# A change to a kernel

A Trainium2 kernel in Tile for eight cores. Each change is traced through the code before it is run; then its result is given, and at the end why.

## The inputs

From the reference program:

~~~python
D_MODEL = 1024
BATCH = 1
SEQ = 256
DEPTH = 2
GRID_W = 64
N_MIXERS = 2
NORM_EPS = 1e-6
ROPE_THETA = 10000.0
RET_HEADS = 4
RET_DK = 256
RET_DV = 512
RET_QK = RET_HEADS * RET_DK
RET_V = RET_HEADS * RET_DV
RET_CHUNK = 128
ATT_HEADS = 8
ATT_KV_HEADS = 2
ATT_HD = 128
ATT_GROUP = ATT_HEADS // ATT_KV_HEADS
ATT_Q = ATT_HEADS * ATT_HD
ATT_KV = ATT_KV_HEADS * ATT_HD
Q_BLOCK = 128
D_FF = 2816
N_EXPERTS = 8
TOP_K = 2
D_FF_EXPERT = 3584
kernel_name = 'hybrid_retention_gqa_moe_adaln_encoder'
_drawn_inputs = setup_float32
def setup_float32(seed: int = 0) -> dict:
    key = jax.random.key(0)
    ks = iter(jax.random.split(key, 40))
    D = D_MODEL
    def nrm(shape, scale):
        return jax.random.normal(next(ks), shape, jnp.float32) * scale
    def gain(n):
        return 1.0 + nrm((n,), 0.02)
    a = 5.0 + jnp.arange(RET_HEADS, dtype=jnp.float32)
    base_logit = jnp.log(2.0 ** a - 1.0)
    inp = {}
    inp['x'] = nrm((BATCH, SEQ, D), 1.0)
    inp['c'] = nrm((BATCH, D), 1.0)
    inp['l0_ada_w'] = nrm((D, 6 * D), 0.5 * D ** -0.5)
    inp['l0_ada_b'] = nrm((6 * D,), 0.01)
    inp['l0_norm1_g'] = gain(D)
    inp['l0_norm2_g'] = gain(D)
    inp['l0_ret_w_in'] = nrm((D, 2 * RET_QK + 2 * RET_V), D ** -0.5)
    inp['l0_ret_decay_logit'] = base_logit[None, :] + nrm((2, RET_HEADS), 0.01)
    inp['l0_ret_gn_g'] = gain(RET_V)
    inp['l0_ret_w_out'] = nrm((RET_V, D), RET_V ** -0.5)
    inp['l0_ffn_w_gate'] = nrm((D, D_FF), D ** -0.5)
    inp['l0_ffn_w_up'] = nrm((D, D_FF), D ** -0.5)
    inp['l0_ffn_w_down'] = nrm((D_FF, D), D_FF ** -0.5)
    inp['l1_ada_w'] = nrm((D, 6 * D), 0.5 * D ** -0.5)
    inp['l1_ada_b'] = nrm((6 * D,), 0.01)
    inp['l1_norm1_g'] = gain(D)
    inp['l1_norm2_g'] = gain(D)
    inp['l1_attn_w_qkv'] = nrm((D, ATT_Q + 2 * ATT_KV), D ** -0.5)
    inp['l1_attn_q_norm_g'] = gain(ATT_HD)
    inp['l1_attn_k_norm_g'] = gain(ATT_HD)
    inp['l1_attn_w_out'] = nrm((ATT_Q, D), ATT_Q ** -0.5)
    inp['l1_moe_w_router'] = nrm((D, N_EXPERTS), D ** -0.5)
    inp['l1_moe_b_router'] = nrm((N_EXPERTS,), 0.01)
    inp['l1_moe_w_gate'] = nrm((N_EXPERTS, D, D_FF_EXPERT), D ** -0.5)
    inp['l1_moe_w_up'] = nrm((N_EXPERTS, D, D_FF_EXPERT), D ** -0.5)
    inp['l1_moe_w_down'] = nrm((N_EXPERTS, D_FF_EXPERT, D), D_FF_EXPERT ** -0.5)
    inp['final_ada_w'] = nrm((D, 2 * D), 0.5 * D ** -0.5)
    inp['final_ada_b'] = nrm((2 * D,), 0.01)
    inp['final_norm_g'] = gain(D)
    return inp
def setup_float32(seed=0):
    import zlib
    import numpy as np
    out = dict(_drawn_inputs(seed))
    spreads = {}
    factors = {'l0_ada_b': 3.97,
     'l0_norm1_g': 5.802,
     'l0_norm2_g': 5.995,
     'l0_ret_gn_g': 6.686,
     'l1_ada_b': 4.733,
     'l1_norm1_g': 8.0,
     'l1_norm2_g': 18.632,
     'l1_attn_q_norm_g': 8.0,
     'l1_attn_k_norm_g': 8.0,
     'l1_moe_b_router': 29.209,
     'final_ada_b': 4.39,
     'final_norm_g': 7.756}
    for name, (base, spread) in spreads.items():
        noise = np.random.default_rng([zlib.crc32(name.encode()), seed]).standard_normal(out[name].shape)
        drawn = base * np.exp(spread * noise) if base else spread * noise
        out[name] = jnp.asarray(drawn.astype(out[name].dtype))
    for name, factor in factors.items():
        out[name] = (out[name] * factor).astype(out[name].dtype)
    return out
def setup_inputs():
    return {k: jnp.asarray(v).astype(jnp.bfloat16) for k, v in setup_float32(0).items()}
~~~

## The kernel

This version passes the check below. Parts that the changes do not touch are left out, as marked.

~~~python
import ml_dtypes
import numpy as np
from concourse import bass, mybir
BF = mybir.dt.bfloat16
F32 = mybir.dt.float32
F16 = mybir.dt.float16
I32 = mybir.dt.int32
ACT = mybir.ActivationFunctionType
ALU = mybir.AluOpType
AX = mybir.AxisListType
ENG = mybir.EngineType
EPS = 1e-6
ALL8 = ("core_a", "core_b", "hbm")
QUAD = ("core_a", "core_b")
def input_shard_spec():
    return {
        "l0_ada_w": (None, ALL8),
        "l0_ada_b": (ALL8,),
        "l1_ada_w": (None, ALL8),
        "l1_ada_b": (ALL8,),
        "final_ada_w": (None, ALL8),
        "final_ada_b": (ALL8,),
# ... lines 23 to 32 left out
def _tables():
    seq = 256
    row = np.repeat(np.arange(4, dtype=np.float32), 64)
    col = np.tile(np.arange(64, dtype=np.float32), 4)
    def axial(dim):
        half = dim // 2
        q = half // 2
        fr = 10000.0 ** (-np.arange(0, q, dtype=np.float32) * 2.0 / half)
        c, s = [], []
        for pos in (row, col):
            ang = pos[:, None] * fr[None, :]
            c += [np.cos(ang), np.cos(ang)]
            s += [-np.sin(ang), np.sin(ang)]
        return np.concatenate(c, 1), np.concatenate(s, 1)
    def tm(a):
        return a.reshape(2, 128, -1).transpose(1, 0, 2).reshape(128, -1)
    cr, sr = axial(256)
# ... lines 50 to 54 left out
    mb = (i < j).astype(np.float32) / 16.0
    ident = np.eye(128, dtype=np.float32)
    tri = (np.arange(128)[:, None] < np.arange(128)[None, :]).astype(np.float32)
    c0 = np.concatenate([ident, tri], 1)
    c1 = np.concatenate([tm(cr), tm(sr), tm(absd), tm(mf), tm(mb)], 1)
    ca32 = np.concatenate([tm(ca), tm(sa)], 1).astype(np.float32)
    iota = np.tile(np.arange(1, 257, dtype=np.float16)[None, :], (128, 1))
    bf = ml_dtypes.bfloat16
    return c0.astype(bf), c1.astype(np.float16), ca32, iota
def kernel(tc, ins, outs):
    nc = tc.nc
    out = outs[0]
    V, S, P, G, D = nc.vector, nc.scalar, nc.tensor, nc.gpsimd, nc.sync
# ... lines 68 to 70 left out
    ca_d = nc.inline_tensor(ca_np, name="catab")
    io_d = nc.inline_tensor(iota_np, name="iotatab")
    SLOT = 14336
    NSLOT = 7
    with tc.sbuf_pool(name="main", bufs=1) as pool:
        cur = [0]
        def at(off, shape, dt, name):
            return pool.tile(shape, dt, name=name, tag=name, offset=off)
        def size(shape, dt):
            n = int(np.prod(shape[1:])) * {BF: 2, F16: 2, F32: 4, I32: 4}[dt]
            return (n + 31) // 32 * 32
        class Region:
            def __init__(self, lo, hi):
                self.lo = self.p = lo
                self.hi = hi
            def t(self, shape, dt, name):
                o = self.p
                self.p += size(shape, dt)
                assert self.p <= self.hi, (name, self.p, self.hi)
                return at(o, shape, dt, name)
            def sub(self, n):
                o = self.p
                self.p += n
                assert self.p <= self.hi, (self.p, self.hi)
                return Region(o, o + n)
        root = Region(0, 207 * 1024)
        per = root.sub(17664)
        rem = root.sub(34 * 1024)
        tmpA = root.sub(17920)
        wdnr = root.sub(6144)
        ring = root.sub(SLOT * NSLOT)
        c0 = per.t([128, 256], BF, "c0")
        ident = c0[:, 0:128]
        tri = c0[:, 128:256]
        ident16 = per.t([128, 128], F16, "ident16")
        onesm = per.t([128, 128], BF, "onesm")
        ones1 = per.t([128, 128], BF, "ones1")
        iota = per.t([128, 256], F16, "iota")
        catab = per.t([128, 2, 2, 128], F32, "catab")
# ... lines 110 to 113 left out
        pay1 = per.t([128, 8], F32, "pay1")
        flat1 = per.t([128, 64], F32, "flat1")
        vrow = per.t([64, 128], BF, "vrow")
        vrow0 = per.t([16, 128], BF, "vrow0")
# ... lines 118 to 129 left out
        shfB = per.t([128, 1024], F32, "shfB")
# ... lines 131 to 135 left out
        grow = per.t([128, 4, 128], F32, "grow")
        r16 = per.t([128, 2], F32, "r16")
        x3t = per.t([128, 2, 128], F32, "x3t")
        bgu = per.t([128, 6], F32, "bgu")
        epsr = per.t([128, 1], F32, "epsr")
        wzero = per.t([128, 512], BF, "wzero")
        stz = per.t([128, 16], F32, "stz")
        m0AG = rem.t([128, 8, 6], F32, "m0AG")
        m1AG = rem.t([128, 8, 8], F32, "m1AG")
        gnAG = rem.t([128, 8, 16], F32, "gnAG")
        xx_lo = rem.p
        x1AG = rem.t([128, 8, 256], F16, "x1AG")
        x2AG = rem.t([128, 8, 256], F16, "x2AG")
        oAG = rem.t([128, 8, 256], F16, "oAG")
        x3AG = rem.t([128, 8, 156], F32, "x3AG")
        rxM = rem.t([128, 8, 256], BF, "rxM")
        uAG = rem.t([128, 8, 132], F32, "uAG")
        z1AG = rem.t([128, 8, 256], F16, "z1AG")
        f1AG = rem.t([128, 8, 256], F16, "f1AG")
        slot = [Region(ring.lo + i * SLOT, ring.lo + (i + 1) * SLOT) for i in range(NSLOT)]
        order = [2, 5, 6, 0, 3, 4, 1]
        mid = Region(slot[3].lo, slot[4].hi)
        last = Region(slot[5].lo, slot[6].hi)
        shared = [m0AG, m1AG, gnAG, z1AG, x1AG, f1AG, x2AG, oAG, x3AG, rxM, uAG]
        sp = D.partition_id()
        dvp = V.partition_id()
        acp = S.partition_id()
        gate = [None]
        def load(out, in_, **kw):
            d = D.dma_start(out=out, in_=in_, **kw)
            if gate[0] is not None:
                tc.add_manual_dep(d.ins, gate[0].ins.name, mybir.DependencyInfo(mybir.DependencyClass.Sync, mybir.DependencyReason.DATA), reason="gate")
                gate[0] = None
        def act_table(n):
            S.add_instruction(mybir.InstLoadActFuncSet(name=nc.get_next_instruction_name(), act_func_set_id=n, ins=[], outs=[]))
        xin = tmpA.t([128, 2, 1024], BF, "xin")
# ... lines 172 to 185 left out
        wdn = at(wdnr.lo, [128, 3, 1024], BF, "wdn")
        def col(ap, lo, n):
            return ap[:, bass.ds(lo, n)].rearrange("(k p) c -> p k c", p=128)
        man = tc.manual_schedule(engines={ENG.SP, ENG.PE, ENG.DVE, ENG.Activation, ENG.Pool})
        man.__enter__()
        act_table(6)
        S.dma_start(out=cT[:], in_=ins["c"].rearrange("o (p k) -> p (o k)", p=128))
        vlist = {"l0_norm2_g": (0, 8), "l1_norm1_g": (8, 8), "l1_norm2_g": (16, 8), "final_norm_g": (24, 8), "l1_ada_b": (32, 6), "final_ada_b": (38, 2), "l0_ret_gn_g": (40, 2)}
        def vload(q, n):
            o, c = vlist[n]
            q.dma_start(out=vrow[o:o + c], in_=ins[n].rearrange("(i p) -> i p", p=128))
        S.dma_start(out=c0[:], in_=c0_d[:, :])
        S.dma_start(out=vrow0[0:8], in_=ins["l0_norm1_g"].rearrange("(i p) -> i p", p=128))
        S.dma_start(out=vrow0[8:14], in_=ins["l0_ada_b"].rearrange("(i p) -> i p", p=128))
# ... lines 200 to 205 left out
        def load_win(i):
            load(win[:, :, i * 256:(i + 1) * 256], col(ins["l0_ret_w_in"], wbase[i], 256))
# ... lines 208 to 217 left out
        with tc.collective(replica_groups=[list(range(8))], shared_outs=[t[:] for t in shared], sems=len(shared)) as cc:
            sem_of = {id(t): cc.sems[i] for i, t in enumerate(shared)}
            def gather(dst, src):
                s = sem_of[id(dst)]
                inc = cc.remote_dma_broadcast_einops(dst[:], src, remote_sem=s, repeat="R p f -> S p R f")
                cc.wait_inc(s, inc, acquire=[dst[:]])
            def alltoall(dst, src):
                s = sem_of[id(dst)]
                inc = cc.remote_dma_broadcast_einops(dst[:], src, remote_sem=s, rearrange="R p S f -> S p R f")
                cc.wait_inc(s, inc, acquire=[dst[:]])
            def rsq(dst, src, scale=None):
                S.activation(out=dst, in_=src, func=ACT.Ln, scale=1.0 if scale is None else scale, bias=epsr[0:dst.shape[0], :])
                S.activation(out=dst, in_=dst, func=ACT.Exp, scale=-0.5)
            def sigm(t):
                S.activation(out=t, in_=t, func=ACT.Exp, scale=-1.0)
                S.activation(out=t, in_=t, func=ACT.Ln, bias=1.0)
                S.activation(out=t, in_=t, func=ACT.Exp, scale=-1.0)
            wt = {}
            todo = [(i, k) for i in range(12) for k in range(0, 8, 2)]
            def moe_load(n):
                for i, k in todo[:n]:
                    e, m = divmod(i, 3)
                    if (e, m) not in wt:
                        wt[e, m] = at(slot[order[i % NSLOT]].lo, [128, 8, 896] if m < 2 else [128, 7, 1024], BF, f"w{i}")
                    src = ins[("l1_moe_w_gate", "l1_moe_w_up", "l1_moe_w_down")[m]][e].rearrange("(k p) c -> p k c", p=128)
                    hi = min(k + 2, 8 if m < 2 else 7)
                    load(wt[e, m][:, k:hi], src[:, k:hi])
                del todo[:n]
            with tc.psum_pool(name="psA", bufs=8) as ps, tc.sbuf_pool(name="small", bufs=2) as sm:
                def pt(shape, dt=F32, name="ps"):
                    return ps.tile(shape, dt, name=name, tag="ps")
                def warm(n):
                    pw_ = pt([128, 512], name="pwarm")
                    for _ in range(n):
                        P.matmul(pw_[:], lhsT=wzero[:, 0:128], rhs=wzero[:], start=True, stop=True)
                ssx = sm.tile([128, 2], F32, name="ssx")
                rsx = sm.tile([128, 2], F32, name="rsx")
# ... lines 255 to 274 left out
                def matvec(dst, w, bias, n):
                    pm = pt([128, 8], name="pm")
                    for i in range(n):
                        for k in range(8):
                            P.matmul(pm[:, i:i + 1], lhsT=w[:, k, i * 128:(i + 1) * 128], rhs=cA[:, k:k + 1], start=k == 0, stop=k == 7)
                    return V.tensor_tensor(out=dst, in0=pm[:, 0:n], in1=bias, op=ALU.add)
# ... lines 281 to 298 left out
                DT = sm.tile([128, 512], F32, name="DT", bufs=1)
                DB = sm.tile([128, 512], F32, name="DB", bufs=1, tag="DB")
# ... lines 301 to 315 left out
                def vmm(dst, c, t):
                    for k in range(8):
                        P.matmul(dst[:, t], lhsT=hT[:, k, t * 128:(t + 1) * 128], rhs=win[:, k, c:c + 256], start=k == 0, stop=k == 7)
# ... lines 319 to 323 left out
                vsb = sm.tile([128, 2, 256], F16, name="vsb", tag="gt")
                for t in range(2):
                    t1 = sm.tile([128, 2, 256], F32, name="t1", bufs=1, tag="t1")
                    t2 = sm.tile([128, 2, 256], F32, name="t2", bufs=1, tag="t2")
                    qr = sm.tile([128, 2, 256], F16, name="qr")
# ... lines 329 to 343 left out
                sd = sm.tile([128, 2, 256], F16, name="sd", tag="ut")
# ... lines 345 to 363 left out
                xg_ = sm.tile([128, 2, 256], F32, name="xg_", bufs=1, tag="t1")
                V.tensor_scalar(out=xg_[:], in0=pg[:], scalar1=-80.0, scalar2=None, op0=ALU.max)
                sg = sm.tile([128, 2, 256], F32, name="sg", bufs=1)
# ... lines 367 to 375 left out
                gpair = sm.tile([128, 2, 16], F32, name="gpair", bufs=1)
                V.tensor_copy(gpair[:], gnAG[:, bass.ds((dvp // 2) * 2, 2), :])
                mv = sm.tile([128, 2, 2], F32, name="mv", bufs=1)
                rgn = sm.tile([128, 2], F32, name="rgn", bufs=1)
                nmr = sm.tile([128, 1], F32, name="nmr", bufs=1)
                zt = sm.tile([128, 2, 256], F16, name="zt", tag="qk")
                yn = sm.tile([128, 2, 256], F32, name="yn", bufs=1, tag="t2")
                gst = sm.tile([128, 2, 2, 6], F32, name="gst", bufs=1)
# ... lines 384 to 392 left out
                zT = [sm.tile([128, 256], F16, name=f"zT{c}", tag="av", bufs=3) for c in range(2)]
# ... lines 394 to 401 left out
                def spread(dst, pieces, buf):
                    for i, p_ in enumerate(pieces):
                        S.copy(out=buf[:, 2 * i], in_=p_[:, 0])
                        last_ = V.tensor_copy(buf[:, 2 * i + 1], p_[:, 1])
                    alltoall(dst, buf[:])
                    gate[0] = last_
                def collect(src):
                    p_ = pt([128, 256], name="pc")
                    for r in range(8):
                        P.matmul(p_[:], lhsT=ident16[:], rhs=src[:, r], start=r == 0, stop=r == 7)
                    return p_
# ... lines 413 to 440 left out
                def resid(dst, src, gate_, pm):
                    last_inst[0] = V.scalar_tensor_tensor(out=dst, in0=pm, scalar=gate_, in1=src, op0=ALU.mult, op1=ALU.add)
                last_inst = [None]
                pc = collect(z1AG)
                xb = sm.tile([128, 256], F16, name="xb")
# ... lines 446 to 460 left out
                def squares(src, dst):
                    for k4 in range(4):
                        if k4 % 2 == 0:
                            S.activation(out=dst[:, 2 * k4:2 * k4 + 2], in_=src[:, 2 * k4:2 * k4 + 2], func=ACT.Square)
                        else:
                            V.tensor_tensor(out=dst[:, 2 * k4:2 * k4 + 2], in0=src[:, 2 * k4:2 * k4 + 2], in1=src[:, 2 * k4:2 * k4 + 2], op=ALU.mult)
                sq = at(tmpA.lo, [128, 8, 256], BF, "sq")
                squares(x1AG, sq)
                rb = sm.tile([128, 256], F32, name="rb", bufs=1)
# ... lines 470 to 484 left out
                for c, (a, b) in enumerate(fch):
                    w = b - a
                    gu = sm.tile([128, 2, 256], F32, name="gu", tag="gu")
                    eg = sm.tile([128, 256], F32, name="eg")
                    av = sm.tile([128, 256], F16, name="av", bufs=3)
# ... lines 490 to 510 left out
                bq = sm.tile([128, 256], F32, name="bq", bufs=1, tag="sg")
# ... lines 512 to 517 left out
                bv = sm.tile([128, 1], F32, name="bv", bufs=1)
# ... lines 519 to 523 left out
                gC = sm.tile([128, 2, 2, 128], F32, name="gC", bufs=1, tag="t1")
                gS = sm.tile([128, 2, 2, 128], F32, name="gS", bufs=1, tag="t2")
                def half(ap, r):
                    return ap.rearrange("p a (h r f) -> p a h r f", h=2, r=2)[:, :, :, r]
                for t in range(2):
                    G.tensor_tensor(out=gC[:, t], in0=qg[:], in1=catab[:, 0, t].unsqueeze(1).broadcast_to([128, 2, 128]), op=ALU.mult)
                    for pr in range(2):
                        G.tensor_tensor(out=half(gS[:, t], pr), in0=half(qg[:], 1 - pr), in1=catab[:, 1, t].rearrange("p (h r f) -> p h r f", h=2, r=2)[:, :, pr].unsqueeze(1).broadcast_to([128, 2, 2, 32]), op=ALU.mult)
                warm(2)
                pc2 = collect(f1AG)
                xb2 = sm.tile([128, 256], F16, name="xb")
                resid(xb2[:], x1T[:], mods0[:, 5:6], pc2[:])
# ... lines 536 to 540 left out
                load(brow[:], ins["l1_moe_b_router"][:].partition_broadcast(128))
                moe_load(7)
                resid(x2T[:], x1T[:], mods0[:, 5:6], pc2[:])
                warm(6)
                isc = float(128 ** -0.5)
                sq2 = at(tmpA.lo, [128, 8, 256], BF, "sq2")
                squares(x2AG, sq2)
                pq = []
                pr_ = pt([128, 2], name="pr_")
                for t in range(2):
                    p_ = pt([128, 384], name="pq")
                    for k in range(8):
                        P.matmul(p_[:], lhsT=x2AG[:, k, t * 128:(t + 1) * 128], rhs=wqs[:, k], start=k == 0, stop=k == 7)
                    pq.append(p_)
                    if t == 0:
                        for t_ in range(2):
                            for k in range(8):
                                P.matmul(pr_[:, t_:t_ + 1], lhsT=sq2[:, k, t_ * 128:(t_ + 1) * 128], rhs=onesm[:, 0:1], start=k == 0, stop=k == 7)
                r2 = sm.tile([128, 2], F32, name="r2", bufs=1)
                rsq(r2[:], pr_[:])
                qTk = sm.tile([128, 2, 256], F16, name="qTk", tag="qr")
                vt = sm.tile([128, 2, 128], F16, name="vt", bufs=1)
                rq = sm.tile([128, 2, 2], F32, name="rq", bufs=1)
                ssq = sm.tile([128, 2, 2], F32, name="ssq", bufs=1)
                qn = [sm.tile([128, 2, 128], F16, name="qn") for _ in range(2)]
                scq = sm.tile([128, 128], F32, name="scq", bufs=1)
                qks, u1s, u2s = [], [], []
                for t in range(2):
                    qk = sm.tile([128, 2, 128], F32, name="qk")
                    V.scalar_tensor_tensor(out=qk[:].rearrange("p a d -> p (a d)"), in0=pq[t][:, 0:256], scalar=r2[:, t:t + 1], in1=bq[:], op0=ALU.mult, op1=ALU.add)
                    qks.append(qk)
                for t in range(2):
# ... lines 573 to 576 left out
                    u1 = sm.tile([128, 2, 128], F32, name="u1", tag="gt")
                    u2 = sm.tile([128, 2, 128], F32, name="u2", tag="ut")
# ... lines 579 to 588 left out
                rqs = sm.tile([128, 2], F32, name="rqs", bufs=1)
                V.tensor_scalar(out=rqs[:], in0=rq[:, :, 0], scalar1=isc, scalar2=None, op0=ALU.mult)
                pTs = sm.tile([128, 2, 256], F16, name="pTs", tag="qr")
                ppt = [pt([128, 256], F16, name="ppt") for _ in range(2)]
                mx = sm.tile([128, 2], F32, name="mx", bufs=1)
                sme = sm.tile([128, 2], F32, name="sme", bufs=1)
# ... lines 595 to 600 left out
                for it in range(2):
                    V.reduce_max(out=mx[:, it:it + 1], in_=pss_[it][:], axis=AX.X)
                    V.scalar_tensor_tensor(out=mx[:, it:it + 1], in0=mx[:, it:it + 1], scalar=-1.0, in1=rqs[:, it:it + 1], op0=ALU.mult, op1=ALU.mult)
                    pe_ = sm.tile([128, 256], F32, name="pe_", tag="gt")
# ... lines 605 to 608 left out
                for it in range(2):
                    V.reciprocal(out=sme[:, it:it + 1], in_=sme[:, it:it + 1])
                    pn = sm.tile([128, 256], F16, name="pn")
# ... lines 612 to 619 left out
                ob = sm.tile([128, 256], F16, name="ob", bufs=1)
# ... lines 621 to 625 left out
                x3p = sm.tile([128, 156], F32, name="x3p", bufs=1)
# ... lines 627 to 631 left out
                for i, c in enumerate((mods1[:, 2:3], mods1[:, 5:6], own5[:, 4:5], own5[:, 3:4])):
                    dg = sm.tile([128, 128], F16, name="dg")
# ... lines 634 to 639 left out
                x2t = sm.tile([128, 2, 128], F32, name="x2t", bufs=1)
# ... lines 641 to 649 left out
                xb3 = sm.tile([128, 256], F16, name="xb")
# ... lines 651 to 653 left out
                for t in range(2):
                    P.matmul(plg[:, t], lhsT=xb3[:, t * 128:(t + 1) * 128], rhs=wrs[:], start=True, stop=True)
                V.tensor_tensor(out=x3t[:], in0=x3t[:], in1=x2t[:], op=ALU.add)
                sq3 = sm.tile([128, 128], F32, name="sq3", tag="pe_")
                for t in range(2):
                    S.activation(out=sq3[:], in_=x3t[:, t], func=ACT.Square, accum_out=x3p[:, 152 + t:153 + t])
                V.tensor_tensor(out=x3p[:, 0:128].bitcast(F16).rearrange("p (t d) -> p t d", t=2), in0=x3t[:], in1=grow[:, 3:4].broadcast_to([128, 2, 128]), op=ALU.mult)
                gate[0] = V.tensor_copy(x3p[:, 128:144], plg[:].rearrange("p t e -> p (t e)"))
                gather(x3AG, x3p[:])
                for h2 in range(2):
                    psf = pt([128, 512], name="psf")
                    for k4 in range(4):
                        k = h2 * 4 + k4
                        dg = sm.tile([128, 128], F16, name="dg")
                        V.tensor_scalar(out=dg[:], in0=ident16[:], scalar1=flat1[:, 48 + k:49 + k], scalar2=None, op0=ALU.mult)
                        P.matmul(psf[:, k4 * 128:(k4 + 1) * 128], lhsT=ones1[:], rhs=dg[:], start=True, stop=True)
                    S.copy(out=shfB[:, h2 * 512:(h2 + 1) * 512], in_=psf[:])
            tmpB = Region(tmpA.lo, tmpA.hi)
            PT = [tmpB.t([128, 2, 256], BF, f"PT{e}") for e in range(4)]
            x3r = at(xx_lo, [128, 2, 8, 128], F16, "x3r")
            Q = tmpB.t([128, 4, 2, 256], F16, "Q")
            moo = tmpB.t([128, 8, 2, 128], BF, "moo")
            ys3 = tmpB.t([128, 2, 1024], BF, "ys3")
            moe_load(len(todo))
            with tc.psum_pool(name="psB", bufs=1) as pp, tc.sbuf_pool(name="moe", bufs=2) as ms:
                wa = [pp.tile([128, 512], F32, name=f"wa{i}") for i in range(4)]
                wb = [pp.tile([128, 512], F32, name=f"wb{i}") for i in range(4)]
                for i, t in enumerate(wa):
                    if i % 2:
                        S.activation(out=t[:], in_=wzero[:], func=ACT.Copy)
                    else:
                        V.memset(t[:], 0.0)
                def small(shape, name, dt=F32):
                    return ms.tile(shape, dt, name=name, bufs=1)
                for t in wb:
                    V.memset(t[:], 0.0)
                own = bass.ds((dvp % 2) * 4, 4)
                red = small([128, 26], "red")
                V.reduce_sum(out=red[:], in_=x3AG[:, :, 128:154].rearrange("p r c -> p c r"), axis=AX.X)
                r3 = small([128, 2], "r3")
                rsq(r3[:], red[:, 24:26], 1.0 / 1024.0)
                V.tensor_scalar(out=r16[:], in0=r3[:], scalar1=16.0, scalar2=None, op0=ALU.mult)
                S.activation(out=x3r[:, 1], in_=x3AG[:, :, 64:128].bitcast(F16), func=ACT.Copy, scale=r16[:, 1:2])
                V.tensor_tensor(out=brt[:], in0=red[:, 16:24], in1=brow[:], op=ALU.add)
                L = small([128, 2, 8], "L")
                m8 = small([128, 2, 8], "m8")
                mk = small([128, 2, 2, 4], "mk")
                mb = small([128, 2, 4], "mb", BF)
                for t in range(2):
                    V.scalar_tensor_tensor(out=L[:, t], in0=red[:, t * 8:(t + 1) * 8], scalar=r3[:, t:t + 1], in1=brt[:], op0=ALU.mult, op1=ALU.add)
                for t in range(2):
                    V.max(out=m8[:, t], in_=L[:, t])
                for t in range(2):
                    V.tensor_scalar(out=mb[:, t], in0=L[:, t, own], scalar1=m8[:, t, 1:2], scalar2=None, op0=ALU.is_ge)
                ppos = wb[3][:, 0:16].rearrange("p (a b) -> p a b", a=4)
                P.matmul(ppos[:, 0], lhsT=tri, rhs=mb[:, 0], start=True, stop=True)
                P.matmul(ppos[:, 1], lhsT=tri, rhs=mb[:, 1], start=True, stop=False)
                P.matmul(ppos[:, 1], lhsT=ones1[:], rhs=mb[:, 0], start=False, stop=True)
                P.matmul(ppos[:, 2], lhsT=ones1[:], rhs=mb[:, 0], start=True, stop=False)
                P.matmul(ppos[:, 2], lhsT=ones1[:], rhs=mb[:, 1], start=False, stop=True)
                V.tensor_scalar(out=x3r[:, 0], in0=x3AG[:, :, 0:64].bitcast(F16), scalar1=r16[:, 0:1], scalar2=None, op0=ALU.mult)
                pos1 = small([128, 2, 4], "pos1")
                V.scalar_tensor_tensor(out=pos1[:], in0=ppos[:, 0:2], scalar=1.0, in1=mb[:], op0=ALU.add, op1=ALU.mult)
                def one_hot(e):
                    for t in range(2):
                        V.tensor_scalar(out=PT[e][:, t], in0=iota[:], scalar1=pos1[:, t, e:e + 1], scalar2=None, op0=ALU.is_equal)
                one_hot(0)
                cnt = small([1, 2, 4], "cnt", I32)
                cf = small([1, 4], "cf")
                V.tensor_scalar(out=cnt[:, 0], in0=ppos[0:1, 2], scalar1=1.0, scalar2=256.0, op0=ALU.max, op1=ALU.min)
                V.tensor_scalar(out=cf[:], in0=ppos[0:1, 2], scalar1=128.5, scalar2=511.0, op0=ALU.is_gt, op1=ALU.mult)
                V.tensor_scalar(out=cnt[:, 1], in0=cf[:], scalar1=1.0, scalar2=None, op0=ALU.add)
                nv = [P.value_load(cnt[0:1, 0, e:e + 1], min_val=1, max_val=256) for e in range(4)]
                n2 = [P.value_load(cnt[0:1, 1, e:e + 1], min_val=1, max_val=512) for e in range(4)]
                sr, sr2 = [], []
                for e in range(4):
                    sr.append(P.shape_register(2 * e))
                    P.move_shape([sr[e]], [[(1, nv[e])]])
                    sr2.append(P.shape_register(2 * e + 1))
                    P.move_shape([sr2[e]], [[(1, n2[e])]])
                def dispatch(e, xe, g, w):
                    for k in (2 * g, 2 * g + 1):
                        o = w[:, (k % 2) * 256:(k % 2) * 256 + 256]
                        for t in range(2):
                            P.matmul(o.shape_from_register(sr[e]), lhsT=x3r[:, t, k], rhs=PT[e][:, t].shape_from_register(sr[e]), start=t == 0, stop=t == 1)
                    S.activation(out=xe[:, 2 * g], in_=w[:, 0:256], func=ACT.Identity, bias=flat1[:, 24 + 2 * g:25 + 2 * g])
                    V.tensor_scalar(out=xe[:, 2 * g + 1], in0=w[:, 256:512], scalar1=flat1[:, 25 + 2 * g:26 + 2 * g], scalar2=None, op0=ALU.add)
                xe = ms.tile([128, 8, 256], BF, name="xe")
                for g in range(4):
                    dispatch(0, xe, g, wb[g])
                df = small([128, 2], "df")
                pw2 = small([128, 2, 2], "pw2")
                V.tensor_tensor(out=df[:], in0=m8[:, :, 0], in1=m8[:, :, 1], op=ALU.subtract)
                S.activation(out=df[:], in_=df[:], func=ACT.Exp, scale=-1.0)
                act_table(18)
                V.tensor_scalar(out=df[:], in0=df[:], scalar1=1.0, scalar2=None, op0=ALU.add)
                V.reciprocal(out=pw2[:, :, 0], in_=df[:])
                V.tensor_scalar(out=pw2[:, :, 1], in0=pw2[:, :, 0], scalar1=-1.0, scalar2=1.0, op0=ALU.mult, op1=ALU.add)
                wc = small([128, 2, 4], "wc")
                for t in range(2):
                    V.tensor_scalar(out=mk[:, t, 0], in0=L[:, t, own], scalar1=m8[:, t, 0:1], scalar2=pw2[:, t, 0:1], op0=ALU.is_equal, op1=ALU.mult)
                    V.tensor_scalar(out=mk[:, t, 1], in0=L[:, t, own], scalar1=m8[:, t, 1:2], scalar2=pw2[:, t, 1:2], op0=ALU.is_equal, op1=ALU.mult)
                V.tensor_tensor(out=wc[:], in0=mk[:, :, 0], in1=mk[:, :, 1], op=ALU.add)
                ys = []
                def combine(e):
                    for b in range(2):
                        for t in range(2):
                            for h in range(2):
                                o = wa[t * 2 + h][:]
                                rr = ys[e][:, b, h * 512:(h + 1) * 512]
                                if b:
                                    o, rr = o.shape_from_register(sr2[e]), rr.shape_from_register(sr2[e])
                                P.matmul(o, lhsT=Q[:, e, b, t * 128:(t + 1) * 128], rhs=rr, start=e == 0 and b == 0, stop=e == 3 and b == 1)
                for e in range(4):
                    ae = ms.tile([128, 7, 256], BF, name="ae")
                    xn = ms.tile([128, 8, 256], BF, name="xe") if e < 3 else None
                    PW = ms.tile([128, 2, 256], F16, name="PW", bufs=1)
                    for f in range(7):
                        w = wa[f % 4]
                        for u in range(2):
                            for k in range(8):
                                P.matmul(w[:, u * 256:u * 256 + 256].shape_from_register(sr[e]), lhsT=wt[e, u][:, k, f * 128:(f + 1) * 128], rhs=xe[:, k].shape_from_register(sr[e]), start=k == 0, stop=k == 7)
                        sgm = ms.tile([128, 256], F32, name="sgm")
                        S.activation(out=sgm[:], in_=w[:, 0:256], func=ACT.Silu)
                        V.tensor_tensor(out=ae[:, f], in0=w[:, 256:512], in1=sgm[:], op=ALU.mult)
                        if f == 0 and e < 3:
                            one_hot(e + 1)
                        elif f == 1:
                            for t in range(2):
                                V.tensor_scalar(out=PW[:, t], in0=iota[:], scalar1=pos1[:, t, e:e + 1], scalar2=wc[:, t, e:e + 1], op0=ALU.is_equal, op1=ALU.mult)
                        elif f == 2:
                            pq_ = wb[2][:].bitcast(F16)[:, 0:512].rearrange("p (b c) -> p b c", b=2)
                            for b in range(2):
                                for t in range(2):
                                    P.transpose(pq_[:, b, t * 128:(t + 1) * 128], PW[:, t, b * 128:(b + 1) * 128], ident16[:])
                            S.copy(out=Q[:, e], in_=pq_)
                        elif f >= 3 and e < 3:
                            dispatch(e + 1, xn, f - 3, wb[2 + f % 2])
                    if e == 3:
                        for c in range(3):
                            combine(c)
                    ys.append(ys3 if e == 3 else ms.tile([128, 2, 1024], BF, name=f"ys{e}", bufs=1))
                    for b in range(2):
                        for f in range(7):
                            for h in range(2):
                                o = wb[2 * b + h][:]
                                rr = wt[e, 2][:, f, h * 512:(h + 1) * 512]
                                if b:
                                    o, rr = o.shape_from_register(sr2[e]), rr.shape_from_register(sr2[e])
                                P.matmul(o, lhsT=ae[:, f, b * 128:(b + 1) * 128], rhs=rr, start=f == 0, stop=f == 6)
                    for b in range(2):
                        S.copy(out=ys[e][:, b, 0:512], in_=wb[2 * b][:])
                        V.tensor_copy(ys[e][:, b, 512:1024], wb[2 * b + 1][:])
                    xe = xn
                act_table(6)
                combine(3)
                for t in range(2):
                    for h in range(2):
                        i_ = wa[t * 2 + h][:].rearrange("p (s d) -> p s d", s=4)
                        S.copy(out=moo[:, h * 4:h * 4 + 2, t], in_=i_[:, 0:2])
                        V.tensor_copy(moo[:, h * 4 + 2:h * 4 + 4, t], i_[:, 2:4])
                alltoall(rxM, moo[:].rearrange("p s t d -> p s (t d)"))
                psm = wb[0][:, 0:256].rearrange("p (t d) -> p t d", t=2)
                for r in range(8):
                    P.matmul(wb[0][:, 0:256], lhsT=ident, rhs=rxM[:, r], start=r == 0, stop=r == 7)
                x4 = small([128, 2, 128], "x4")
                payu = small([128, 132], "payu")
                V.memset(payu[:, 130:132], 0.0)
                V.tensor_tensor(out=x4[:], in0=psm, in1=grow[:, 1:2].broadcast_to([128, 2, 128]), op=ALU.mult)
                V.tensor_tensor(out=x4[:], in0=x4[:], in1=x3t[:], op=ALU.add)
                sq4 = small([128, 128], "sq4")
                for t in range(2):
                    S.activation(out=sq4[:], in_=x4[:, t], func=ACT.Square, accum_out=payu[:, 128 + t:129 + t])
                V.tensor_tensor(out=payu[:, 0:128].bitcast(BF).rearrange("p (t d) -> p t d", t=2), in0=x4[:], in1=grow[:, 2:3].broadcast_to([128, 2, 128]), op=ALU.mult)
                gather(uAG, payu[:])
                ss5 = small([128, 2], "ss5")
                V.reduce_sum(out=ss5[:], in_=uAG[:, :, 128:130].rearrange("p r t -> p t r"), axis=AX.X)
                r5 = small([128, 2], "r5")
                rsq(r5[:], ss5[:], 1.0 / 1024.0)
                ofin = ms.tile([128, 2, 1024], BF, name="ofin", tag="xe")
                for t in range(2):
                    for h in range(2):
                        o = ofin[:, t, h * 512:(h + 1) * 512].rearrange("p (r d) -> p r d", r=4)
                        V.scalar_tensor_tensor(out=o, in0=uAG[:, h * 4:(h + 1) * 4, t * 64:(t + 1) * 64].bitcast(BF), scalar=r5[:, t:t + 1], in1=shfB[:, h * 512:(h + 1) * 512].rearrange("p (r d) -> p r d", r=4), op0=ALU.mult, op1=ALU.add)
                    D.dma_start(out=out[0, t * 128:(t + 1) * 128, :], in_=ofin[:, t])
                man.__exit__(None, None, None)
~~~

## The check

Each version is built for the chip and then run in the instruction-level simulator with its race detector on. The run must end, and the outputs must be finite and agree with the reference within bounds. A version can fail by a data race, a semaphore race, a deadlock, NaN or inf, wrong values, a read of memory that it has not written, or a refusal by the build. The simulator fills memory that was never written with NaN and refuses most reads of bytes that still belong to an earlier tile. Tile gives a tile its slot at its first write; tiles of one tag take their slots in the order in which the code first writes them, while other ready work may be reordered; a deadlock over slots is found when the kernel is built. The race detector takes semaphore waits and drains, with what follows from them, as order. Queue order serves between TensorE's matmuls and transposes, except in the row-tile case below; on another engine it does not order a compute instruction's write after an earlier compute instruction's read, whatever the distance. It also counts as data races, when nothing orders them, two engines on one PSUM bank and 32-partition quadrant, reads included; two matmuls from different row tiles of one tiling mode into one bank and quadrant; and two Pool instructions in which different Q7 cores both read or both write the same 16 partitions, the cores being counted from each operand's start partition. A wait on an engine's compute instruction covers its earlier compute instructions. Most reads of SBUF or PSUM bytes last written under another tensor's name are refused, padding included.

## Change 1, to the kernel above

~~~diff
--- before.py
+++ after.py
@@ -71,7 +71,7 @@
     ca_d = nc.inline_tensor(ca_np, name="catab")
     io_d = nc.inline_tensor(iota_np, name="iotatab")
     SLOT = 14336
-    NSLOT = 7
+    NSLOT = 8
     with tc.sbuf_pool(name="main", bufs=1) as pool:
         cur = [0]
         def at(off, shape, dt, name):
@@ -98,7 +98,7 @@
         rem = root.sub(34 * 1024)
         tmpA = root.sub(17920)
         wdnr = root.sub(6144)
-        ring = root.sub(SLOT * NSLOT)
+        ring = root.sub(SLOT * 7)
         c0 = per.t([128, 256], BF, "c0")
         ident = c0[:, 0:128]
         tri = c0[:, 128:256]
@@ -144,16 +144,17 @@
         m1AG = rem.t([128, 8, 8], F32, "m1AG")
         gnAG = rem.t([128, 8, 16], F32, "gnAG")
         xx_lo = rem.p
+        z1AG = rem.t([128, 8, 256], F16, "z1AG")
+        f1AG = rem.t([128, 8, 256], F16, "f1AG")
         x1AG = rem.t([128, 8, 256], F16, "x1AG")
         x2AG = rem.t([128, 8, 256], F16, "x2AG")
+        oAG_off = rem.p
         oAG = rem.t([128, 8, 256], F16, "oAG")
         x3AG = rem.t([128, 8, 156], F32, "x3AG")
         rxM = rem.t([128, 8, 256], BF, "rxM")
         uAG = rem.t([128, 8, 132], F32, "uAG")
-        z1AG = rem.t([128, 8, 256], F16, "z1AG")
-        f1AG = rem.t([128, 8, 256], F16, "f1AG")
-        slot = [Region(ring.lo + i * SLOT, ring.lo + (i + 1) * SLOT) for i in range(NSLOT)]
-        order = [2, 5, 6, 0, 3, 4, 1]
+        slot = [Region(ring.lo + i * SLOT, ring.lo + (i + 1) * SLOT) for i in range(7)] + [Region(xx_lo, xx_lo + SLOT)]
+        order = [2, 5, 6, 0, 3, 4, 1, 7]
         mid = Region(slot[3].lo, slot[4].hi)
         last = Region(slot[5].lo, slot[6].hi)
         shared = [m0AG, m1AG, gnAG, z1AG, x1AG, f1AG, x2AG, oAG, x3AG, rxM, uAG]
@@ -541,7 +542,15 @@
                 load(brow[:], ins["l1_moe_b_router"][:].partition_broadcast(128))
                 moe_load(7)
                 resid(x2T[:], x1T[:], mods0[:, 5:6], pc2[:])
-                warm(6)
+                for h2 in range(2):
+                    psf = pt([128, 512], name="psf")
+                    for k4 in range(4):
+                        k = h2 * 4 + k4
+                        dg = sm.tile([128, 128], F16, name="dg")
+                        V.tensor_scalar(out=dg[:], in0=ident16[:], scalar1=flat1[:, 48 + k:49 + k], scalar2=None, op0=ALU.mult)
+                        P.matmul(psf[:, k4 * 128:(k4 + 1) * 128], lhsT=ones1[:], rhs=dg[:], start=True, stop=True)
+                    S.copy(out=shfB[:, h2 * 512:(h2 + 1) * 512], in_=psf[:])
+                warm(3)
                 isc = float(128 ** -0.5)
                 sq2 = at(tmpA.lo, [128, 8, 256], BF, "sq2")
                 squares(x2AG, sq2)
@@ -660,33 +669,21 @@
                 V.tensor_tensor(out=x3p[:, 0:128].bitcast(F16).rearrange("p (t d) -> p t d", t=2), in0=x3t[:], in1=grow[:, 3:4].broadcast_to([128, 2, 128]), op=ALU.mult)
                 gate[0] = V.tensor_copy(x3p[:, 128:144], plg[:].rearrange("p t e -> p (t e)"))
                 gather(x3AG, x3p[:])
-                for h2 in range(2):
-                    psf = pt([128, 512], name="psf")
-                    for k4 in range(4):
-                        k = h2 * 4 + k4
-                        dg = sm.tile([128, 128], F16, name="dg")
-                        V.tensor_scalar(out=dg[:], in0=ident16[:], scalar1=flat1[:, 48 + k:49 + k], scalar2=None, op0=ALU.mult)
-                        P.matmul(psf[:, k4 * 128:(k4 + 1) * 128], lhsT=ones1[:], rhs=dg[:], start=True, stop=True)
-                    S.copy(out=shfB[:, h2 * 512:(h2 + 1) * 512], in_=psf[:])
             tmpB = Region(tmpA.lo, tmpA.hi)
             PT = [tmpB.t([128, 2, 256], BF, f"PT{e}") for e in range(4)]
-            x3r = at(xx_lo, [128, 2, 8, 128], F16, "x3r")
+            x3r = at(oAG_off, [128, 2, 8, 128], F16, "x3r")
             Q = tmpB.t([128, 4, 2, 256], F16, "Q")
             moo = tmpB.t([128, 8, 2, 128], BF, "moo")
             ys3 = tmpB.t([128, 2, 1024], BF, "ys3")
+            us = at(wdnr.lo, [128, 2, 384], F32, "us")
             moe_load(len(todo))
             with tc.psum_pool(name="psB", bufs=1) as pp, tc.sbuf_pool(name="moe", bufs=2) as ms:
                 wa = [pp.tile([128, 512], F32, name=f"wa{i}") for i in range(4)]
                 wb = [pp.tile([128, 512], F32, name=f"wb{i}") for i in range(4)]
-                for i, t in enumerate(wa):
-                    if i % 2:
-                        S.activation(out=t[:], in_=wzero[:], func=ACT.Copy)
-                    else:
-                        V.memset(t[:], 0.0)
+                for t in wa + wb + wb[0:1]:
+                    P.matmul(t[:], lhsT=wzero[:, 0:128], rhs=wzero[:], start=True, stop=True)
                 def small(shape, name, dt=F32):
                     return ms.tile(shape, dt, name=name, bufs=1)
-                for t in wb:
-                    V.memset(t[:], 0.0)
                 own = bass.ds((dvp % 2) * 4, 4)
                 red = small([128, 26], "red")
                 V.reduce_sum(out=red[:], in_=x3AG[:, :, 128:154].rearrange("p r c -> p c r"), axis=AX.X)
@@ -706,31 +703,29 @@
                 for t in range(2):
                     V.tensor_scalar(out=mb[:, t], in0=L[:, t, own], scalar1=m8[:, t, 1:2], scalar2=None, op0=ALU.is_ge)
                 ppos = wb[3][:, 0:16].rearrange("p (a b) -> p a b", a=4)
+                P.matmul(ppos[:, 2], lhsT=ones1[:], rhs=mb[:, 0], start=True, stop=False)
+                P.matmul(ppos[:, 2], lhsT=ones1[:], rhs=mb[:, 1], start=False, stop=True)
                 P.matmul(ppos[:, 0], lhsT=tri, rhs=mb[:, 0], start=True, stop=True)
                 P.matmul(ppos[:, 1], lhsT=tri, rhs=mb[:, 1], start=True, stop=False)
                 P.matmul(ppos[:, 1], lhsT=ones1[:], rhs=mb[:, 0], start=False, stop=True)
-                P.matmul(ppos[:, 2], lhsT=ones1[:], rhs=mb[:, 0], start=True, stop=False)
-                P.matmul(ppos[:, 2], lhsT=ones1[:], rhs=mb[:, 1], start=False, stop=True)
-                V.tensor_scalar(out=x3r[:, 0], in0=x3AG[:, :, 0:64].bitcast(F16), scalar1=r16[:, 0:1], scalar2=None, op0=ALU.mult)
+                cnt = small([1, 2, 4], "cnt", I32)
+                cf = small([1, 4], "cf")
+                V.tensor_scalar(out=cnt[:, 0], in0=ppos[0:1, 2], scalar1=1.0, scalar2=256.0, op0=ALU.max, op1=ALU.min)
                 pos1 = small([128, 2, 4], "pos1")
                 V.scalar_tensor_tensor(out=pos1[:], in0=ppos[:, 0:2], scalar=1.0, in1=mb[:], op0=ALU.add, op1=ALU.mult)
                 def one_hot(e):
                     for t in range(2):
                         V.tensor_scalar(out=PT[e][:, t], in0=iota[:], scalar1=pos1[:, t, e:e + 1], scalar2=None, op0=ALU.is_equal)
                 one_hot(0)
-                cnt = small([1, 2, 4], "cnt", I32)
-                cf = small([1, 4], "cf")
-                V.tensor_scalar(out=cnt[:, 0], in0=ppos[0:1, 2], scalar1=1.0, scalar2=256.0, op0=ALU.max, op1=ALU.min)
+                V.tensor_scalar(out=x3r[:, 0], in0=x3AG[:, :, 0:64].bitcast(F16), scalar1=r16[:, 0:1], scalar2=None, op0=ALU.mult)
                 V.tensor_scalar(out=cf[:], in0=ppos[0:1, 2], scalar1=128.5, scalar2=511.0, op0=ALU.is_gt, op1=ALU.mult)
                 V.tensor_scalar(out=cnt[:, 1], in0=cf[:], scalar1=1.0, scalar2=None, op0=ALU.add)
-                nv = [P.value_load(cnt[0:1, 0, e:e + 1], min_val=1, max_val=256) for e in range(4)]
-                n2 = [P.value_load(cnt[0:1, 1, e:e + 1], min_val=1, max_val=512) for e in range(4)]
-                sr, sr2 = [], []
-                for e in range(4):
-                    sr.append(P.shape_register(2 * e))
-                    P.move_shape([sr[e]], [[(1, nv[e])]])
-                    sr2.append(P.shape_register(2 * e + 1))
-                    P.move_shape([sr2[e]], [[(1, n2[e])]])
+                sr = [P.shape_register(2 * e) for e in range(4)]
+                sr2 = [P.shape_register(2 * e + 1) for e in range(4)]
+                def extent(reg, b, e):
+                    v = nc.values_load(cnt[0:1, b, e:e + 1], engines=(ENG.PE,), min_val=1, max_val=(256, 512)[b], skip_runtime_bounds_check_because="cnt is clamped to 1..256 (row 0) and is 1 or 512 (row 1) by construction")
+                    P.move_shape([reg], [[(1, v)]])
+                extent(sr[0], 0, 0)
                 def dispatch(e, xe, g, w):
                     for k in (2 * g, 2 * g + 1):
                         o = w[:, (k % 2) * 256:(k % 2) * 256 + 256]
@@ -755,15 +750,25 @@
                     V.tensor_scalar(out=mk[:, t, 1], in0=L[:, t, own], scalar1=m8[:, t, 1:2], scalar2=pw2[:, t, 1:2], op0=ALU.is_equal, op1=ALU.mult)
                 V.tensor_tensor(out=wc[:], in0=mk[:, :, 0], in1=mk[:, :, 1], op=ALU.add)
                 ys = []
-                def combine(e):
-                    for b in range(2):
-                        for t in range(2):
-                            for h in range(2):
-                                o = wa[t * 2 + h][:]
-                                rr = ys[e][:, b, h * 512:(h + 1) * 512]
+                def down(e, ae, halves):
+                    y = ys3 if e == 3 else ms.tile([128, 2, 1024], BF, name=f"ys{e}", bufs=1)
+                    ys.append(y)
+                    for b, hs in ((1, (0, 1)),) + (((0, (0,)), (0, (1,))) if halves else ((0, (0, 1)),)):
+                        for f in range(7):
+                            for h in hs:
+                                o = wb[2 * b + h][:]
+                                rr = wt[e, 2][:, f, h * 512:(h + 1) * 512]
                                 if b:
                                     o, rr = o.shape_from_register(sr2[e]), rr.shape_from_register(sr2[e])
-                                P.matmul(o, lhsT=Q[:, e, b, t * 128:(t + 1) * 128], rhs=rr, start=e == 0 and b == 0, stop=e == 3 and b == 1)
+                                P.matmul(o, lhsT=ae[:, f, b * 128:(b + 1) * 128], rhs=rr, start=f == 0, stop=f == 6)
+                        if len(hs) == 2:
+                            S.copy(out=y[:, b, 0:512], in_=wb[2 * b][:])
+                            V.tensor_copy(y[:, b, 512:1024], wb[2 * b + 1][:])
+                        else:
+                            h = hs[0]
+                            S.copy(out=y[:, b, h * 512:h * 512 + 288], in_=wb[h][:, 0:288])
+                            V.tensor_copy(y[:, b, h * 512 + 288:(h + 1) * 512], wb[h][:, 288:512])
+                prev = None
                 for e in range(4):
                     ae = ms.tile([128, 7, 256], BF, name="ae")
                     xn = ms.tile([128, 8, 256], BF, name="xe") if e < 3 else None
@@ -778,41 +783,46 @@
                         V.tensor_tensor(out=ae[:, f], in0=w[:, 256:512], in1=sgm[:], op=ALU.mult)
                         if f == 0 and e < 3:
                             one_hot(e + 1)
+                            extent(sr[e + 1], 0, e + 1)
                         elif f == 1:
+                            if prev is not None:
+                                down(e - 1, prev, False)
+                            extent(sr2[e], 1, e)
                             for t in range(2):
                                 V.tensor_scalar(out=PW[:, t], in0=iota[:], scalar1=pos1[:, t, e:e + 1], scalar2=wc[:, t, e:e + 1], op0=ALU.is_equal, op1=ALU.mult)
-                        elif f == 2:
-                            pq_ = wb[2][:].bitcast(F16)[:, 0:512].rearrange("p (b c) -> p b c", b=2)
+                        if f == 5:
+                            pq_ = wb[0][:].bitcast(F16)[:, 0:512].rearrange("p (b c) -> p b c", b=2)
                             for b in range(2):
                                 for t in range(2):
                                     P.transpose(pq_[:, b, t * 128:(t + 1) * 128], PW[:, t, b * 128:(b + 1) * 128], ident16[:])
                             S.copy(out=Q[:, e], in_=pq_)
-                        elif f >= 3 and e < 3:
-                            dispatch(e + 1, xn, f - 3, wb[2 + f % 2])
-                    if e == 3:
-                        for c in range(3):
-                            combine(c)
-                    ys.append(ys3 if e == 3 else ms.tile([128, 2, 1024], BF, name=f"ys{e}", bufs=1))
-                    for b in range(2):
-                        for f in range(7):
-                            for h in range(2):
-                                o = wb[2 * b + h][:]
-                                rr = wt[e, 2][:, f, h * 512:(h + 1) * 512]
-                                if b:
-                                    o, rr = o.shape_from_register(sr2[e]), rr.shape_from_register(sr2[e])
-                                P.matmul(o, lhsT=ae[:, f, b * 128:(b + 1) * 128], rhs=rr, start=f == 0, stop=f == 6)
-                    for b in range(2):
-                        S.copy(out=ys[e][:, b, 0:512], in_=wb[2 * b][:])
-                        V.tensor_copy(ys[e][:, b, 512:1024], wb[2 * b + 1][:])
+                        if f >= 3 and e < 3:
+                            dispatch(e + 1, xn, f - 3, wb[(2, 3, 1, 2)[f - 3]])
+                    prev = ae
                     xe = xn
-                act_table(6)
-                combine(3)
-                for t in range(2):
-                    for h in range(2):
+                def combine(e, b, h):
+                    for t in range(2):
+                        o = wa[t * 2 + h][:]
+                        rr = ys[e][:, b, h * 512:(h + 1) * 512]
+                        if b:
+                            o, rr = o.shape_from_register(sr2[e]), rr.shape_from_register(sr2[e])
+                        P.matmul(o, lhsT=Q[:, e, b, t * 128:(t + 1) * 128], rhs=rr, start=e == 0 and b == 0, stop=e == 3 and b == 0)
+                for h in (1, 0):
+                    for c in range(3):
+                        for b in range(2):
+                            combine(c, b, h)
+                down(3, prev, True)
+                for h in range(2):
+                    for b in (1, 0):
+                        combine(3, b, h)
+                    for t in range(2):
                         i_ = wa[t * 2 + h][:].rearrange("p (s d) -> p s d", s=4)
                         S.copy(out=moo[:, h * 4:h * 4 + 2, t], in_=i_[:, 0:2])
                         V.tensor_copy(moo[:, h * 4 + 2:h * 4 + 4, t], i_[:, 2:4])
+                act_table(6)
                 alltoall(rxM, moo[:].rearrange("p s t d -> p s (t d)"))
+                for _ in range(10):
+                    P.matmul(wb[1][:], lhsT=wzero[:, 0:128], rhs=wzero[:], start=True, stop=True)
                 psm = wb[0][:, 0:256].rearrange("p (t d) -> p t d", t=2)
                 for r in range(8):
                     P.matmul(wb[0][:, 0:256], lhsT=ident, rhs=rxM[:, r], start=r == 0, stop=r == 7)
@@ -832,8 +842,10 @@
                 rsq(r5[:], ss5[:], 1.0 / 1024.0)
                 ofin = ms.tile([128, 2, 1024], BF, name="ofin", tag="xe")
                 for t in range(2):
-                    for h in range(2):
-                        o = ofin[:, t, h * 512:(h + 1) * 512].rearrange("p (r d) -> p r d", r=4)
-                        V.scalar_tensor_tensor(out=o, in0=uAG[:, h * 4:(h + 1) * 4, t * 64:(t + 1) * 64].bitcast(BF), scalar=r5[:, t:t + 1], in1=shfB[:, h * 512:(h + 1) * 512].rearrange("p (r d) -> p r d", r=4), op0=ALU.mult, op1=ALU.add)
+                    def cols(ap, a, b):
+                        return ap[:, a * 128:b * 128].rearrange("p (r d) -> p r d", d=128)
+                    S.activation(out=cols(us[:, t], 0, 3), in_=uAG[:, 5:8, t * 64:(t + 1) * 64].bitcast(BF), func=ACT.Copy, scale=r5[:, t:t + 1])
+                    G.tensor_tensor(out=ofin[:, t, 640:1024], in0=us[:, t], in1=shfB[:, 640:1024], op=ALU.add)
+                    V.scalar_tensor_tensor(out=cols(ofin[:, t], 0, 5), in0=uAG[:, 0:5, t * 64:(t + 1) * 64].bitcast(BF), scalar=r5[:, t:t + 1], in1=cols(shfB, 0, 5), op0=ALU.mult, op1=ALU.add)
                     D.dma_start(out=out[0, t * 128:(t + 1) * 128, :], in_=ofin[:, t])
                 man.__exit__(None, None, None)
~~~

### Trace

1. The hunks in order:
- `NSLOT = 8`, while `ring` keeps `SLOT * 7`.
- `z1AG`, `f1AG` move to `xx_lo`; `oAG_off` is recorded; slot 7 is `Region(xx_lo, xx_lo + SLOT)`; `order` gains 7.
- The `psf`/`dg`/`shfB` block moves from after `gather(x3AG, ...)` to before the QKV matmuls, replacing three `warm` matmuls.
- `x3r` moves to `oAG_off`; `us` is new at `wdnr.lo`.
- Memsets of `wa`/`wb` become zero matmuls.
- `ppos` column 2 goes first; `cnt`, `cf` are reordered; `extent` loads one count at a time.
- `down(e)` runs inside pass e+1 at f=1; transposes move to `wb[0]` at f=5; dispatch banks are 2, 3, 1, 2.
- All combines follow the loop; `act_table(6)` moves later; ten matmuls go to `wb[1]`.
- The last output is split over ACT, Pool and DVE.

2. Space in `rem`: 192 + 256 + 512 = 960 bytes, five f16 gathers of 4096 = 20480, `x3AG` 4992, `rxM` 4096, `uAG` 4224. The sum is 34752 of 34816, and only the order changed. `x3r` is 2·8·128·2 = 4096 bytes, exactly `oAG`. `us` is 3072 bytes inside the 6144 of `wdnr`. The space fits.

3. Slot 7 covers `z1AG`, `f1AG`, `x1AG` and the first 2048 bytes of `x2AG`. Which tile lands there? `order[i % NSLOT]` gives 7 at i=7, weight (2,1): 8·896·2 = 14336 bytes, exactly the slot. `moe_load(7)` covers only three pieces of i=3 and all of i=4, in slots 0 and 3. So w7 is created by `moe_load(len(todo))`, after every printed reader of the four gathers (`collect`, `squares`, the QKV matmuls). Could a peer still write there? Each gather's `cc.wait_inc(s, inc, acquire=[dst[:]])` waits for the whole increment before those readers, and none of the four is gathered again. Tile orders the load after the readers. Overlays of `xx_lo` in omitted lines cannot be judged.

4. Weight reuse: w8..w11 take slots 2, 5, 6, 0, held by w0, w1, w2, w3. w10 waits for w2, now read by `down(0)` at e=1, f=1; w10 is needed only at e=3. w11 waits for w3, last read in e=1 and needed in `down(3)`. PE reaches those releases without needing w10 or w11, so the SP queue makes no cycle.

5. Moved `shfB`: it reads `flat1[:, 48:56]`. The writer of `flat1` is in omitted lines; `m1AG` is 8 by 8 columns and was gathered for layer 1, whose `bq` is formed earlier. Nothing printed puts that write later. `dg` has two buffers: DVE's third write waits for PE's first matmul, and PE awaits nothing later of DVE. `psf` takes two of eight `ps` slots, and `pc2` is released by the preceding `resid`. `gate[0]` still names the `plg` copy, and the next `load` is still in the remaining `moe_load`.

6. `x3r` overwrites `oAG`: its writes use `r16`, derived from `x3AG`, and come after the attention-output readers in code order. Tile's overlap dependency covers the WAR. Both halves are written before `dispatch(0)` reads them.

7. PSUM start: is every byte written before a full-width read of a register-shaped result? `for t in wa + wb + wb[0:1]` writes 512 columns on 128 partitions of all eight banks with `start=True`, from `wzero`, already read by `warm`. Stale columns therefore begin at zero.

8. `ppos` groups share `wb[3]`. Order: column 2 start then accumulate, column 0 start, column 1 start then accumulate. The Trainium skill's PSUM page says a start clears the bank's written-bits but not data. Column 2 is complete before column 0 starts, and no group is open when another starts.

9. Counts: `extent(sr[0],0,0)` follows `cnt[:,0]`; sr[e+1] is set at f=0, before dispatch at f=3; sr2[e] at f=1, after `down(e-1)` used sr2[e-1]. First trip: sr2[0] at e=0 f=1, used at e=1. Last: sr2[3] at e=3 f=1, used after the loop. Both rows of `cnt` are written before these PE loads. The keyword signature of `nc.values_load` is not shown, a residual build risk.

10. Banks in a middle trip, e=1. f=1: `down(0)` writes `wb[2]`, `wb[3]`, then `wb[0]`, `wb[1]`. f=3 and 4: dispatch to 2, 3. f=5: transposes in `wb[0]`, then dispatch to `wb[1]`. f=6: `wb[2]`. Could f16 leftovers in `wb[0]` be read as fp32? Its next writer is `down(1)`, b=0, with all 512 columns, so no. If n2=1, `wb[2]` and `wb[3]` keep finite dispatch values past column 0; `combine` then uses only column 0, against zero `Q` rows for b=1.

11. Pools: `ae` has two slots. At e=1, f=0 the writes take slot 1 while `prev` is slot 0; e=2 takes slot 0 after `down(0)`. `PW`, single, is written at f=1 and read at f=5. `xe`: xe0, xn0, xn1, xn2, then `ofin` in slot 0, whose last reader was e=2. No first write awaits a later reader.

12. `combine`: the group in `wa[t*2+h]` starts at c=0, b=0 and ends at e=3, b=0. Between, `down(3)` touches only `wb`. For h=1, then 0, six terms each are added; then b=1 and b=0 of expert 3. All eight terms reach each bank once. `Q[:,3]` was copied at f=5.

13. Half evacuation: `S.copy(... wb[h][:, 0:288])` and `V.tensor_copy(... wb[h][:, 288:512])` read one bank from two engines. The skill's PSUM page calls this a collision even for reads. Does anything order them? Tile serializes a same-bank pair of two engines within a tensor; `wb[h]` is one tensor. Closed, as is the `moo` pair. Columns 0:288 and 288:512 leave no gap.

14. `act_table(6)` comes after the last copies and before Square, Ln and Exp. The skill's ScalarE page lists copy as filler in every set, so the `moo` copies are right under set 18. The ten matmuls on `wb[1]` follow its copies by Tile's WAR and are not read.

15. Output: ACT writes `us[:, t]`, 3·128 = 384 columns, from `uAG[:, 5:8]`; Pool adds `shfB[:, 640:1024]`; DVE writes columns 0:640. All Pool operands are SBUF. 640 + 384 = 1024, and the output DMA depends on both writers. `us` is fully written under its own name first.

16. No step ended in a fault. The riskiest new access is weight w7 over four remotely written gathers, closed by `cc.wait_inc(s, inc, acquire=[dst[:]])` plus the tracked readers. Residual doubt rests on omitted `flat1` lines and the `values_load` call. The forecast is that the version passes.

Verdict before the run: it passes the check (chance of passing: 82 in 100).

### Result

The version passed the check.

## Why change 1 passed

A near version read memory that it had not written, or went out of bounds:

~~~text
concourse.bass_interp.WorkerFailure: Worker process crashed during simulation: 1 (exit code 1), 2 (exit code 1), 3 (exit code 1), 4 (exit code 1), 5 (exit code 1), 6 (exit code 1), 7 (exit code 1)
Worker 1 raised RuntimeError: Attempt to read data for psum tensor wb1_1198 (id: 69) accessed memory that's potentially conflicting with
- pwarm_1101 (line 249, id: 60)
(The other workers' errors are in this exception's `raised`, and on stderr.)
~~~

From that version to this one:

~~~diff
--- before.py
+++ after.py
@@ -681,8 +681,6 @@
                 wa = [pp.tile([128, 512], F32, name=f"wa{i}") for i in range(4)]
                 wb = [pp.tile([128, 512], F32, name=f"wb{i}") for i in range(4)]
-                for t in wa:
-                    S.activation(out=t[:], in_=wzero[:], func=ACT.Copy)
-                for _ in range(9):
-                    P.matmul(wb[0][:], lhsT=wzero[:, 0:128], rhs=wzero[:], start=True, stop=True)
+                for t in wa + wb + wb[0:1]:
+                    P.matmul(t[:], lhsT=wzero[:, 0:128], rhs=wzero[:], start=True, stop=True)
                 def small(shape, name, dt=F32):
                     return ms.tile(shape, dt, name=name, bufs=1)
~~~

The easiest place to break is the start of the eight PSUM banks. `dispatch` writes `o.shape_from_register(sr[e])`, only as many columns as the expert has tokens, but evacuates full width: `in_=w[:, 0:256]` on ACT and `in0=w[:, 256:512]` on DVE. The first `dispatch(0, xe, g, wb[g])` uses all four `wb` banks, so each needs its 512 columns written beforehand.

In this version `for t in wa + wb + wb[0:1]` with the full-width zero matmul does that, in place of the `V.memset` and ACT fills of the earlier passing kernel.

The near version filled `wa` by ACT and aimed all nine matmuls at `wb[0]`. `wb[0]` was therefore whole, and `wb[1]` was the first bank read with columns never written under its name. The message names `wb1_1198` against `pwarm_1101`, an old `warm` tile of the earlier pool. It does not name the reading instruction; likely it is the `dispatch` evacuation at g=1. `wb[2]` and `wb[3]` had no full-width fill there either (not run).

The deciding rule is the checker's, an instance of it shown by the message: most reads of bytes that still belong to an earlier tile are refused.

On a chip. No chip run of this version is shown, and a pass in the simulator leaves that open.

The trace in hindsight. Step 7 decided it: it asked whether every byte is written before a full-width read of a register-shaped result, and closed that with the loop over `wa + wb + wb[0:1]`, exactly the lines that differ from the near version. Step 16 names weight w7 as the riskiest access instead; the near version's run puts the closest known failure at step 7. The pass settles step 9's doubt over the `nc.values_load` call, and step 5's over `flat1`, whose writer is left out, as far as this check tests it. Step 3's omitted overlays at `xx_lo` are likewise settled for this run only.

To carry over. When a change replaces the initialisation of PSUM banks, check bank by bank that each one read at full width after a register-shaped matmul was first written at full width under its own tile name.
